# A change to a kernel

A Trainium2 kernel in Tile. Each change is traced through the code before it is run; then its result is given, and at the end why.

## The inputs

From the reference program:

~~~python
D_MODEL = 1024
BATCH = 1
SEQ = 256
DEPTH = 1
GRID_W = 64
CTX_LEN = 256
GLA_HEADS = 4
GLA_DK = 64
GLA_DV = 128
GLA_WIDTH = GLA_HEADS * GLA_DV
GATE_RANK = 16
GATE_NORMALIZER = 16.0
CHUNK = 64
POOL_WINDOWS = (2, 4, 8, 16)
POOL_GROUP = 128
POOL_WIDTH = POOL_GROUP * len(POOL_WINDOWS)
MIX_WIDTH = GLA_WIDTH + POOL_WIDTH
Q_COLS = GLA_HEADS * GLA_DK
K_COLS = GLA_HEADS * GLA_DK
V_COLS = GLA_WIDTH
G_COLS = GLA_WIDTH
A_COLS = 2 * GATE_RANK
P_COLS = POOL_WIDTH
OFF_K = Q_COLS
OFF_V = OFF_K + K_COLS
OFF_G = OFF_V + V_COLS
OFF_A = OFF_G + G_COLS
OFF_P = OFF_A + A_COLS
IN_COLS = OFF_P + P_COLS
N_GROUPS = 4
EXPERTS_PER_GROUP = 8
N_EXPERTS = N_GROUPS * EXPERTS_PER_GROUP
TOP_K_INNER = 2
D_EXPERT = 256
EPS = 1e-6
Q_BLOCK = 128
ROPE_THETA = 10000.0
GN_EPS = 1e-5
NEG_BIG = -1e30
A_HEADS = 8
A_HEAD_DIM = 64
IDX_HEADS = 8
IDX_DIM = 64
TOPK_MAX = 256
A_WIDTH = A_HEADS * A_HEAD_DIM
R_HEADS = 4
R_QK_DIM = 128
R_V_DIM = 256
R_WIDTH = R_HEADS * R_V_DIM
D_FF = 2816
def setup_inputs(seed=0):
    out = dict(first_inputs(seed))
    for name, value in second_inputs(seed + 1).items():
        if name != "x":
            out[name + "_2"] = value
    return out
def setup_inputs(seed=0):
    import zlib
    import numpy as np
    out = dict(_drawn_inputs(seed))
    spreads = {}
    factors = {'gla_norm_g': 2.784,
     'pool_scale': 3.337,
     'ffn1_norm_2': 4.737,
     'mix_norm_2': 2.789,
     'ret_gn_2': 6.997,
     'ffn2_norm_2': 5.49,
     'ple_norm_2': 8.0}
    for name, (base, spread) in spreads.items():
        noise = np.random.default_rng([zlib.crc32(name.encode()), seed]).standard_normal(out[name].shape)
        drawn = base * np.exp(spread * noise) if base else spread * noise
        out[name] = __import__('jax').numpy.asarray(drawn.astype(out[name].dtype))
    for name, factor in factors.items():
        out[name] = (out[name] * factor).astype(out[name].dtype)
    return out
~~~

## The kernel

This version passes the check below. Parts that the changes do not touch are left out, as marked.

~~~python
from contextlib import ExitStack, contextmanager
import numpy as np
import concourse.bass as bass
import concourse.tile as tile
from concourse import mybir
from concourse._compat import with_exitstack
F32 = mybir.dt.float32
F32R = mybir.dt.float32r
I32 = mybir.dt.int32
BF16 = mybir.dt.bfloat16
AF = mybir.ActivationFunctionType
ALU = mybir.AluOpType
AX = mybir.AxisListType
PSUM = bass.MemoryType.PSUM
P = 128
D = 1024
KD = 8
NE = 32
NU = 11
CAP = 32
NEG = -1e30
GONE = -3e38
TWO_PI_A = 6.28125
TWO_PI_B = float(np.float32(2 * np.pi - 6.28125))
TWO_PI_C = float(2 * np.pi - 6.28125 - float(np.float32(2 * np.pi - 6.28125)))
PI_SAFE = 3.1415925
def shape_constants():
# ... lines 28 to 30 left out
    blocks = [
# ... lines 32 to 34 left out
        np.concatenate([k // 64 == m[:, 0:32], k // 64 == m[:, 0:32] - 2, np.tile(np.arange(1, 33)[None, :], (P, 1)),
# ... lines 36 to 42 left out
    ]
    cst = np.stack(blocks, 1).astype(np.float32).reshape(P, -1)
    def window(n, w):
        lo = w // 2
        hi = w - 1 - lo
        i = np.arange(n)
        a, b = np.clip(i - lo, 0, n), np.clip(i + hi + 1, 0, n)
        mat = (i[None, :] >= a[:, None]) & (i[None, :] < b[:, None])
        return mat / (b - a)[:, None]
# ... lines 52 to 71 left out
def body(ctx: ExitStack, tc: tile.TileContext, I, out, dbg=None):
    nc = tc.nc
    mm = nc.tensor.matmul
    V, S, G = nc.vector, nc.scalar, nc.gpsimd
    cp = ctx.enter_context(tc.tile_pool(name="cp", bufs=1))
    xp = ctx.enter_context(tc.tile_pool(name="xp", bufs=1))
    gp4 = ctx.enter_context(tc.tile_pool(name="gp4", bufs=10))
    gp2 = ctx.enter_context(tc.tile_pool(name="gp2", bufs=7))
    gp1 = ctx.enter_context(tc.tile_pool(name="gp1", bufs=6))
    sp = ctx.enter_context(tc.tile_pool(name="sp", bufs=2))
    psa = ctx.enter_context(tc.tile_pool(name="psa", bufs=4, space=PSUM))
    psb = ctx.enter_context(tc.tile_pool(name="psb", bufs=4, space=PSUM))
    ends = {"left": ctx.enter_context(ExitStack()), "right": ctx.enter_context(ExitStack())}
    kinds, turn_of = {}, {}
    SHAPES = {"g4": ([P, 1024], F32), "raw": ([P, 2048], F32), "hi": ([P, 1024], F32R), "lo": ([P, 1024], F32R), "mw": ([P, 3, 2 * D], F32)}
    def weight_pools(side, *pools):
        ends[side].close()
        for kind in SHAPES:
            kinds[kind] = [x for x in kinds.get(kind, []) if x[0] != side]
            turn_of[kind] = 0
        for kind, bufs in pools:
            name = f"{kind}{side[0]}{sum(x[0] == side for x in kinds[kind])}"
            pool = ends[side].enter_context(tc.tile_pool(name=name, bufs=bufs, side=side, reuse_waits="tile"))
            kinds[kind] += [(side, pool)] * bufs
    def weight(kind, name=None, dt=None):
        of = kinds[kind]
        pool = of[turn_of[kind] % len(of)][1]
        turn_of[kind] += 1
        shape, dt0 = SHAPES[kind]
        return pool.tile(shape, dt or dt0, tag=kind, name=name or kind)
    def t4x(name, dt=F32):
        return weight("g4", name, dt)
    weight_pools("left", ("raw", 3), ("hi", 4), ("lo", 4), ("g4", 4))
    weight_pools("right", ("raw", 2), ("hi", 2), ("lo", 2))
    def acc():
        return psa.tile([P, 512], F32, tag="acc", name="acc")
    def bank():
        return psb.tile([P, 512], F32, tag="mm", name="mm")
    def small(n, name, bufs=2, dt=F32):
        return sp.tile([P, n], dt, tag=name, name=name, bufs=bufs)
    def t4(name, dt=F32):
        return gp4.tile([P, 1024], dt, tag="g4", name=name)
    def t2(name, dt=F32):
        return gp2.tile([P, 512], dt, tag="g2", name=name)
    def t1(name, dt=F32):
        return gp1.tile([P, 256], dt, tag="g1", name=name)
    def blocks(name, n, dt=F32, x=0):
        tiles = [(t4x if i < x else t4)(f"{name}{i}", dt).rearrange("p (a b) -> p a b", b=256) for i in range((n + 3) // 4)]
        return [tiles[k // 4][:, k % 4, :] for k in range(n)], tiles
    def blocks2(name, n, x=0):
        tiles = [(t4x if i < x else t4)(f"{name}{i}", F32R).rearrange("p (a i b) -> p a i b", a=2, i=2) for i in range(n // 2)]
        return [tiles[k // 2][:, k % 2] for k in range(n)]
    def show(name, ap):
        if dbg is not None and name in dbg:
            nc.sync.dma_start(dbg[name], ap)
    def v2(ap):
        return ap.rearrange("p (a b) -> p a b", a=2)
    def v4(ap):
        return ap.rearrange("p (a b) -> p a b", a=4)
    def load(src, a, b):
        t = weight("raw")
        v = t[:, : a * b].rearrange("p (a b) -> p a b", a=a)
        asked[:] = [nc.sync.dma_start(v, src)]
        return v
    asked = []
    behind = []
    @contextmanager
    def after(instructions):
        with ExitStack() as order:
            for i in instructions:
                order.enter_context(tc.issue_after(i.ins))
            yield
    def split(raw):
        a, b = raw.shape[1], raw.shape[2]
        hi = weight("hi")
        lo = weight("lo")
        h = hi[:, : a * b].rearrange("p (a b) -> p a b", a=a)
        l = lo[:, : a * b].rearrange("p (a b) -> p a b", a=a)
        with after(behind):
            split_act(h, l, raw)
        return h, l
    def kxn(w, k0, nk, c0, n):
        return load(w[k0 * P:(k0 + nk) * P, c0:c0 + n].rearrange("(k p) f -> p k f", p=P), nk, n)
    def split_act(hi, lo, src):
        S.copy(hi, src)
        return V.tensor_tensor(lo, src, hi.bitcast(F32), op=ALU.subtract)
    newton = []
    def rsqrt(ss, n, scale, eps, name, ss2=None):
# ... lines 160 to 185 left out
    def rms(xt):
        ss = small(2, "rmsss", 4)
        junk = gp2.tile([P, 1024], BF16, tag="g2", name="junk")
        for i in range(2):
            c = slice(i * 512, (i + 1) * 512)
            S.activation(junk[:, c], xt[:, c], AF.Square, accum_out=ss[:, i:i + 1])
        return rsqrt(ss[:, 0:1], 1, 1.0 / D, 1e-6, "rms", ss[:, 1:2])
    def row_bcast(dst, row, n):
        nc.sync.dma_start(dst, bass.AP(tensor=row.tensor, offset=row.offset, ap=[[0, P], [1, n]]))
        return dst
    cst = cp.tile([P, 4, P], F32, name="cst")
    ident, ones = cst[:, 0, :], cst[:, 1, :]
    iota, pow4, mine = cst[:, 3, 64:96], cst[:, 3, 96:107], cst[:, 3, 112:120]
    tri = t4("tri", F32R)[:, 0:640]
    LF, LB, SF, SB, AFW = (tri[:, i * P:(i + 1) * P] for i in range(5))
    csil = small(16, "csil", 1).rearrange("p (v k) -> p v k", v=2)
    for v, name in enumerate((I["c"][0], I["c_ctx"])):
        nc.scalar.dma_start(csil[:, v, :], name.rearrange("(p k) -> p k", k=KD))
    vrow = t1("vrow")[:20, :P]
    nc.scalar.dma_start(cst, I["cst"][:, 0:512].rearrange("p (a b) -> p a b", b=P))
    nc.scalar.dma_start(vrow[0:8, :], I["norm1_g"][0].rearrange("(k p) -> k p", p=P))
    nc.scalar.dma_start(vrow[8:12, :], I["pool_scale"][0].rearrange("(k p) -> k p", p=P))
    nc.scalar.dma_start(vrow[12:20, :], I["ret_gn_2"][0].rearrange("(k p) -> k p", p=P))
    b12 = t2("b12")[:12, :]
    nc.scalar.dma_start(b12, I["b_ada"][0].rearrange("(j n) -> j n", n=512))
    g2T = cp.tile([P, KD], F32, name="g2T")
    nc.scalar.dma_start(g2T.rearrange("p (b k) -> p b k", k=4), I["norm2_g"][0].rearrange("(b p k) -> p b k", p=P, k=4))
    xres = xp.tile([P, 2, D], F32, name="xres")
    xT2 = xp.tile([P, KD, 2, 256], F32R, name="xT2")
    xTh, xTl = xT2[:, :, 0, :], xT2[:, :, 1, :]
    cstr = cp.tile([P, 3, P], F32R, name="cstr")
    identr, onesr, strictr = (cstr[:, i, :] for i in range(3))
    CI = cp.tile([P, 2, 32], F32R, name="CI")
    vT = cp.tile([P, 20], F32, name="vT")
    sT = cp.tile([P, KD, 32], F32, name="sT")
    G.memset(sT, 0.0)
    S.activation(sT[:, :, 0:2], csil.rearrange("p v k -> p k v"), AF.Silu)
    ps = bank()
    nc.tensor.transpose(ps[:, :20], vrow, ident[:20, :20])
    V.tensor_copy(vT, ps[:, :20])
    V.tensor_copy(cstr, cst[:, 0:3, :])
    V.tensor_copy(CI, v2(cst[:, 3, 0:64]))
    g1T = vT[:, 0:8]
    pscT = vT[:, 8:12]
    rgnT = vT[:, 12:20]
    def tok_mm(pa, lhs, raw, n, starts, stops, kh, skip=(0, 0), k2s=(0, 1)):
        for k2 in k2s:
            hi, lo = split(raw[:, 2 * k2:2 * k2 + 2, :])
            for s, (h_, l_) in enumerate(lhs):
                for t in range(2):
                    c = slice(t * P, (t + 1) * P)
                    for kk in range(2):
                        k = 4 * kh + 2 * k2 + kk
                        o, z = pa[s][t][:, skip[s]:n], slice(skip[s], n)
                        mm(o, h_[k][:, c], hi[:, kk, z], start=k == starts, stop=False)
                        mm(o, l_[k][:, c], hi[:, kk, z], start=False, stop=False)
                        mm(o, h_[k][:, c], lo[:, kk, z], start=False, stop=k == stops)
    def tok_panel(lhs, w, c0, n, skip=(0, 0), between=None):
        pa = [(acc(), acc()) for _ in lhs]
        for kh in range(2):
            tok_mm(pa, lhs, kxn(w, 4 * kh, 4, c0, n), n, 0, KD - 1, kh, skip)
            if between:
                between()
        return pa
    def col_block(raw, x2, nk):
        hi, lo = split(raw)
        pb = bank()
        for k in range(nk):
            mm(pb, hi[:, k, :], x2[k], start=k == 0, stop=False, skip_group_check=True)
        for k in range(nk):
            mm(pb[:, 0:256], lo[:, k, :], x2[k][:, 0:256], start=False, stop=k == nk - 1, skip_group_check=True)
        return pb
    def halves(dst, pb):
        S.copy(dst, pb[:, 256:512])
        V.tensor_tensor(dst, dst, pb[:, 0:256], op=ALU.add)
    def down(w, nk, hh, hl, order=None, between=None):
        pa = [[acc() for _ in range(2)] for _ in range(2)]
        order = order or list(range(0, nk, 2))
        seq = [k + kk for k in order for kk in range(2)]
        def step(k, t, hi, lo, ns=(0, 1)):
            c = slice(t * P, (t + 1) * P)
            for n in ns:
                mm(pa[t][n], hh[k][:, c], hi[:, 0, n * 512:(n + 1) * 512], start=k == seq[0], stop=False)
            for n in ns:
                mm(pa[t][n], hl[k][:, c], hi[:, 0, n * 512:(n + 1) * 512], start=False, stop=False)
            for n in ns:
                mm(pa[t][n], hh[k][:, c], lo[:, 0, n * 512:(n + 1) * 512], start=False, stop=k == seq[-1])
        late = []
        for k0 in order:
            if between and k0 == order[len(order) // 2]:
                between()
            raw = kxn(w, k0, 2, 0, D)
            for kk in range(2):
                parts = split(raw[:, kk:kk + 1, :])
                step(k0 + kk, 0, *parts)
                if k0 + kk in seq[-4:]:
                    late.append((k0 + kk, parts))
                else:
                    step(k0 + kk, 1, *parts)
        for n in range(2):
            for k, parts in late:
                step(k, 1, *parts, ns=(n,))
        return pa
    def ffn_pair(wg, wu, c0, hh, hl, k0):
        rg, ru = kxn(wg, 0, 8, c0[0], 256), kxn(wu, 0, 8, c0[1], 256)
        for m in range(2):
            sg, su = t1("ffsg"), t1("ffsu")
            for dst, raw in ((sg, rg), (su, ru)):
                halves(dst, col_block(raw[:, :, m * P:(m + 1) * P], xT2_, KD))
            S.activation(sg, sg, AF.Silu)
            V.tensor_tensor(sg, sg, su, op=ALU.mult)
            split_act(hh[k0 + m], hl[k0 + m], sg)
    xTh_ = [xTh[:, k, :] for k in range(KD)]
    xTl_ = [xTl[:, k, :] for k in range(KD)]
    xT2_ = [xT2[:, k].rearrange("p i c -> p (i c)") for k in range(KD)]
    w_in = I["w_in"][0]
    w_ada = I["w_ada"][0].rearrange("(p k) f -> p k f", k=KD)
    def ada_half(b, k2):
        w = weight("raw").rearrange("p (j k f) -> p j k f", j=2, k=2)
        for j in range(2):
            nc.sync.dma_start(w[:, j], w_ada[:, 2 * k2:2 * k2 + 2, D * j + 512 * b:D * j + 512 * b + 512])
        return w
    halves_a = [ada_half(0, 0)]
    cin = [t4x("cin"), t4x("cin")]
    for t in range(2):
        nc.sync.dma_start(cin[t], I["ctx"][0, t * P:(t + 1) * P, :])
    halves_a.append(ada_half(0, 1))
    for t in range(2):
        nc.sync.dma_start(xres[:, t, :], I["x"][0, t * P:(t + 1) * P, :])
    halves_a += [ada_half(0, 2), ada_half(0, 3)]
    first = kxn(w_in, 0, 4, 0, 512)
    msel = small(4, "msel", 1).rearrange("p (j v) -> p j v", j=2)
    pairs = ident.rearrange("p (e j v) -> p e j v", e=2, j=2)[:, :, :, 0:2]
    V.tensor_tensor(msel, pairs[:, 0], pairs[:, 1], op=ALU.add)
    def ada_part(pa, w, k2):
        for kk in range(2):
            for j in range(2):
                i = 2 * kk + j
                mm(pa[32 * i:32 * i + 32, :], sT[:, 2 * k2 + kk, :], w[:, j, kk, :], start=k2 == 0,
                   stop=k2 == 3 and kk == 1, skip_group_check=True)
    gaT = [cp.tile([P, 4, 2], F32, name=f"gaT{b}") for b in range(2)]
    modT = [cp.tile([P, 4, 2, 2], F32, name=f"modT{b}") for b in range(2)]
    def ada_end(pa, b):
        for j in range(2):
            sel = ident[:12, 2 * j + b:2 * j + b + 1].to_broadcast([12, 32])
            mm(pa[32 * j:32 * j + 32, :], sel, b12, start=False, stop=True, skip_group_check=True)
        row = t2("modrow")
        S.copy(row, pa)
        pt = bank()
        for s in range(4):
            mm(pt[:, 4 * s:4 * s + 4], row[:, s * P:(s + 1) * P], msel.rearrange("p j v -> p (j v)"), start=True, stop=True)
        V.tensor_copy(modT[b], pt[:, 0:16].rearrange("p (s j v) -> p s j v", s=4, j=2))
        V.scalar_tensor_tensor(gaT[b], modT[b][:, :, 1, :], 1.0, g1T[:, 4 * b:4 * b + 4, None].to_broadcast([P, 4, 2]),
                               op0=ALU.add, op1=ALU.mult)
    def ada_wide(j):
        part = t4x("ada")
        G.memset(part, 0.0)
        nc.sync.dma_start(part[0:1, :], I["b_ada"][0:1, j * D:(j + 1) * D])
        return part
    def ada_step(part, j, k2):
        w = load(w_ada[:, 2 * k2:2 * k2 + 2, j * D:(j + 1) * D], 2, D)
        for kk in range(2):
            V.scalar_tensor_tensor(part, w[:, kk, :], sT[:, 2 * k2 + kk, 0:1], part, op0=ALU.mult, op1=ALU.add)
    def spread(part, add=None, mul=None):
        for n in range(2):
            c = slice(n * 512, (n + 1) * 512)
            pb = bank()
            mm(pb, ones, part[:, c], start=True, stop=True)
            if mul is None:
                S.copy(part[:, c], pb)
            else:
                V.scalar_tensor_tensor(part[:, c], pb, add, mul[:, c], op0=ALU.add, op1=ALU.mult)
    wa = t1("wa").rearrange("p (k f) -> p k f", f=32)
    wd = t2("wd")[:65, :]
    V.memset(wd, 0.0)
    def norm_T(src, name):
        xn = [t4("xn"), t4("xn")]
        dst, tiles = blocks(name, KD)
        rr = [rms(src[t]) for t in range(2)]
        for t in range(2):
            S.activation(xn[t], src[t], AF.Copy, scale=rr[t])
        for k2 in range(4):
            pb = bank()
            for kk in range(2):
                for t in range(2):
                    k = 2 * k2 + kk
                    nc.tensor.transpose(pb[:, kk * 256 + t * P: kk * 256 + (t + 1) * P],
                                        xn[t][:, k * P:(k + 1) * P], ident)
            V.tensor_copy(tiles[k2 // 2][:, 2 * (k2 % 2):2 * (k2 % 2) + 2, :], v2(pb))
        return dst, tiles
    cT, cTt = norm_T(cin, "cT")
    xT, xTt = norm_T([xres[:, 0, :], xres[:, 1, :]], "xT")
    cTh, cTht = blocks("cTh", KD, F32R)
    cTl, cTlt = blocks("cTl", KD, F32R)
    cL, xL = (cTh, cTl), (xTh_, xTl_)
    def modulate(b):
        for src, tiles, v, hs, ls in ((cT, cTt, 1, cTht, cTlt),
                                      (xT, xTt, 0, [xTh[:, 0:4, :], xTh[:, 4:8, :]], [xTl[:, 0:4, :], xTl[:, 4:8, :]])):
            for s in range(4):
                k = 4 * b + s
                V.tensor_scalar(src[k], src[k], gaT[b][:, s, v:v + 1], modT[b][:, s, 0, v:v + 1], op0=ALU.mult, op1=ALU.add)
            split_act(hs[b], ls[b], tiles[b])
            if v == 0:
                show(f"hT{b}", tiles[b])
    pa = bank()
    for k2 in range(4):
        ada_part(pa, halves_a[k2], k2)
    ada_end(pa, 0)
    modulate(0)
    halves_b = [ada_half(1, k2) for k2 in range(4)]
    nc.sync.dma_start(wa, w_in[:, 1536:1568].rearrange("(k p) f -> p k f", p=P))
    first = [first, kxn(w_in, 4, 4, 0, 512)]
    for i in range(2):
        for d in range(2):
            nc.sync.dma_start(wd[32 * i + 16 * d:32 * i + 16 * d + 16, 256 * d:256 * d + 256], I["w_decay"][0, d])
    nc.sync.dma_start(wd[64:65, :], I["b_decay"][0:1].rearrange("o d k -> o (d k)"))
    pq = [(acc(), acc()), (acc(), acc())]
    pa = bank()
    for k2 in range(2):
        tok_mm(pq, (cL, xL), first[0], 512, 0, KD - 1, 0, (256, 0), (k2,))
        ada_part(pa, halves_b[2 * k2], 2 * k2)
        ada_part(pa, halves_b[2 * k2 + 1], 2 * k2 + 1)
    ada_end(pa, 1)
    modulate(1)
    gsel = small(2, "gsel", 1)
    V.tensor_tensor(gsel, ident[:, 0:64:32], ident[:, 64:128:32], op=ALU.add)
    def gate_load():
        return [load(w_ada[:, k:k + 2, 5 * D:6 * D], 2, D) for k in (0, 4, 2, 6)]
    grow = cp.tile([P, 512], F32, name="grow")
    def gate_moe(ws_):
        pa = bank()
        for i in range(2):
            for kk in range(2):
                for kh in range(2):
                    for n in range(2):
                        j = 2 * kh + n
                        mm(pa[32 * j:32 * j + 32, :], sT[:, 4 * kh + 2 * i + kk, :],
                           ws_[2 * i + kh][:, kk, n * 512:(n + 1) * 512],
                           start=i == 0 and kk == 0, stop=i == 1 and kk == 1 and kh == 1, skip_group_check=True)
        for n in range(2):
            mm(pa[32 * n:32 * n + 32, :], ident[:12, 10 + n:11 + n].to_broadcast([12, 32]), b12, start=False, stop=True,
               skip_group_check=True)
        S.copy(grow, pa)
    tok_mm(pq, (cL, xL), first[1], 512, 0, KD - 1, 1, (256, 0))
    wah = weight("hi", "wah")[:, :512].rearrange("p (k f) -> p k f", k=KD)
    split_act(wah[:, :, 0:32], wah[:, :, 32:64], wa)
    aT = {}
    for s, (h_, l_) in (("c", cL), ("x", xL)):
        pb = bank()
        for k in range(KD):
            for w, x in ((wah, h_[k]), (wah[:, :, 0:32], l_[k]))[::1 if k == 0 else -1]:
                mm(pb[:w.shape[2], :256], w[:, k, :], x, start=k == 0 and x is h_[0], stop=k == KD - 1 and x is h_[k])
        t = t1("aT" + s)[:65, :]
        V.memset(t[64:65, :], 1.0)
        V.tensor_copy(t[0:64, :], pb[:64, :256])
        aT[s] = t
    tri0 = weight("raw")[:, 0:640]
    nc.sync.dma_start(tri0, I["cst"][:, 512:])
    S.copy(tri, tri0)
    la = [t4("la"), t4("la")]
    lt = [t4("lt"), t4("lt")]
    for i, s in enumerate("cx"):
        for t in range(2):
            pb = bank()
            c = slice(t * 512, (t + 1) * 512)
            mm(pb, aT[s][:, t * P:(t + 1) * P], wd, start=True, stop=True)
            last = S.activation(lt[i][:, c], pb, AF.Abs)
            V.tensor_scalar(la[i][:, c], pb, 0.0, None, op0=ALU.min)
    for i in range(2):
        with after([last]):
            last = S.activation(lt[i], lt[i], AF.Exp, scale=-1.0)
    for i in range(2):
        with after([last]):
            S.activation(lt[i], lt[i], AF.Ln, bias=1.0)
        V.tensor_tensor(la[i], la[i], lt[i], op=ALU.subtract)
    show("la", la[1])
    both = []
    for i in range(2):
        both.append((t4("lh", F32R), t4("ll", F32R)))
        split_act(*both[i], la[i])
    lac, lax = ([[x[:, t * 512:(t + 1) * 512] for x in both[i]] for t in range(2)] for i in range(2))
    def sums(o, terms):
        n = 2 * len(terms)
        for i, (mask, x, c) in enumerate((m, x, c) for m, both, c in terms for x in both):
            mm(o, mask, x[:, c], start=i == 0, stop=i == n - 1)
    wide = {}
    steps = [(j, k2) for j in (2, 3, 4) for k2 in range(4)]
    ada_share = iter((0, 1, 2, 2, 2, 2, 9, 9))
    def ada_some(n=None):
        for _ in range(next(ada_share) if n is None else n):
            if steps:
                j, k2 = steps.pop(0)
                if k2 == 0:
                    wide[j] = ada_wide(j)
                ada_step(wide[j], j, k2)
# ... lines 481 to 484 left out
    for t in range(2):
        S.copy(ck[:, t, :], pq[0][t][:, 256:512])
        S.copy(qk[:, t, :], pq[1][t])
    pv = tok_panel((cL, xL), w_in, 512, 512, (0, 0), ada_some)
    cv = v2(t4("cv"))
    v_ = v2(t4("v"))
    for t in range(2):
        S.copy(cv[:, t, :], pv[0][t])
        S.copy(v_[:, t, :], pv[1][t])
    show("qk", qk)
    ada_some(3)
    ek = t4("ek").rearrange("p (t d c) -> p t d c", t=2, d=2)
    F_, B_ = slice(0, 256), slice(256, 512)
# ... lines 498 to 519 left out
    dec = cp.tile([P, 2, 2, 4], F32, name="dec")
    pd = bank()
    sums(pd[:32, :], [(CI[:, t, :], lax[t], slice(0, 512)) for t in range(2)])
    drow = t2("drow")[:32, :]
    S.copy(drow, pd[:32, :])
    pd = bank()
    for u in range(4):
# ... lines 527 to 545 left out
    kbT = v4(t4("kbT"))
    for src, dst in ((eb, qbT), (enb, kbT)):
        for t in range(2):
            pb = bank()
            for u in range(4):
                nc.tensor.transpose(pb[:, u * P:(u + 1) * P], src[:, t, u // 2, (u % 2) * P:(u % 2) * P + P], ident)
            S.copy(dst[:, :, t * P:(t + 1) * P], v4(pb))
    gate_moe(gate_load())
    for d in range(2):
        for n in ((0, 1, 2) if d == 0 else (3, 2, 1)):
            r = slice((n % 2) * 64, (n % 2) * 64 + 64)
            pb = bank()
            for h in range(4):
                mm(pb[(h % 2) * 64:(h % 2) * 64 + 64, (h // 2) * P:(h // 2 + 1) * P],
                   est[r, n // 2, d, h * 64:(h + 1) * 64], v_[r, n // 2, h * P:(h + 1) * P],
                   start=True, stop=True)
            nn = n + 1 if d == 0 else n - 1
            for p2 in range(2):
# ... lines 564 to 566 left out
    for t in range(2):
        for d, mask in ((0, LF), (1, LB)):
# ... lines 569 to 571 left out
            for h in range(4):
                r = slice((h % 2) * 64, (h % 2) * 64 + 64)
                o = (pe, po)[h % 2][:, (h // 2) * P:(h // 2 + 1) * P]
                mm(o, kbT[r, 2 * d + h // 2, t * P:(t + 1) * P], qbT[r, 2 * d + h // 2, t * P:(t + 1) * P],
                   start=True, stop=True)
            w4 = w.rearrange("p (a b) c -> p a b c", b=2)
            for b, pb in ((0, pe), (1, po)):
                V.copy_predicated(w4[:, :, b, :], mask[:, None, :].to_broadcast([P, 2, P]).bitcast(I32),
                                  v2(pb[:, 0:256]))
        V.tensor_tensor(sc[t][0], sc[t][0], sc[t][1], op=ALU.add)
    catT, catt = blocks("catT", KD)
    cah, caht = blocks("cah", KD, F32R)
    cal, calt = blocks("cal", KD, F32R)
    pp = tok_panel((xL,), w_in, 1568, 512, (0, 0), ada_some)
    p_ = v2(t4("p_"))
    for t in range(2):
        S.copy(p_[:, t, :], pp[0][t])
    pm = load(I["poolmat"].rearrange("p (a b) -> p a b", b=256), 8, 256)
    wp = v4(t2("wp"))
    nc.sync.dma_start(wp, I["w_pool"][0].rearrange("g c d -> c g d"))
    mT = v4(t4("mT"))
    for g2 in range(2):
        pb = bank()
        for gi in range(2):
            g = 2 * g2 + gi
            for kt in range(2):
                mm(pb[:, gi * 256:(gi + 1) * 256], p_[:, kt, g * P:(g + 1) * P], pm[:, 2 * g + kt, :],
                   start=kt == 0, stop=kt == 1)
        S.copy(mT[:, 2 * g2:2 * g2 + 2, :], v2(pb))
    for g in range(4):
        pb = bank()
        mm(pb[:, :256], wp[:, g, :], mT[:, g, :], start=True, stop=True)
        S.activation(catT[4 + g], pb[:, :256], AF.Copy, scale=pscT[:, g:g + 1])
    split_act(caht[1], calt[1], catt[1])
    ada_some(16)
    gta, shm, gm = wide[2], wide[3], wide[4]
    experts = [list(range(3 * u, min(3 * u + 3, NE))) for u in range(NU)]
    wi, wo = {}, {}
    def unit_load(src, e, pieces=1):
        t = weight("mw")
        n = 2 * D // pieces
        for c in range(0, 2 * D, n):
            nc.sync.dma_start(t[:, :len(e), c:c + n], src[:, :, c:c + n])
        return t
    def unit_loads(u, some=3):
        e = experts[u]
        a, b = e[0], e[-1] + 1
        for h in range(2):
            if h < some and (u, h) not in wi:
                wi[u, h] = unit_load(I["w_expert_in"][0, a:b, 512 * h:512 * h + 512, :].rearrange(
                    "e (p k) f -> p e (k f)", k=4), e, 4 if u == NU - 1 and h == 1 else 1)
        if some > 2 and u not in wo:
            wo[u] = unit_load(I["w_expert_out"][0, a:b].rearrange("e (p k) f -> p e (k f)", k=2), e)
    def channels(k):
        return slice(512 * (k // 4) + k % 4, 512 * (k // 4) + 512, 4)
# ... lines 627 to 634 left out
    def columns():
        pb = bank()
        for i, part in enumerate((shm, gm)):
            for n in range(2):
                j = 32 * (2 * i + n)
                mm(pb[j:j + 32, :], ones[:, 0:32], part[:, n * 512:(n + 1) * 512], start=True, stop=True)
        row = t2("modrow")
        S.copy(row, pb)
        pb = bank()
        for k in range(4):
            nc.tensor.transpose(pb[:, k * P:(k + 1) * P], row[:, channels(k)], ident)
        cols = pb.rearrange("p (k j c) -> p c j k", j=4, c=32)
        V.tensor_copy(shT.rearrange("p (j k) -> p j k", j=2), cols[:, 0, 0:2])
# ... lines 648 to 650 left out
        for k in range(2):
            for j in range(4):
                mm(pb[32 * j:32 * j + 32, 0:40], shT[:, 2 * j + k:2 * j + k + 1].to_broadcast([P, 32]), wr[:, 2 * j + k, :],
                   start=k == 0, stop=k == 1)
        row = small(40, "brow", 1)
        V.tensor_scalar(row, pb[:, 0:40], 1.0 / 32.0, None, op0=ALU.mult)
        mm(pb[:, 64:104], ones, row, start=True, stop=True)
        V.tensor_copy(base, pb[:, 64:104])
        V.memset(base[:, 4:8], GONE)
# ... lines 660 to 663 left out
    for t in range(2):
        ss = small(4, "oss")
        junk = t1("ojunk")[:, :P]
        for h in range(4):
            c0 = 256 * t + (h // 2) * P
            o = (pe, po)[h % 2][:, c0:c0 + P]
            r = slice((h % 2) * 64, (h % 2) * 64 + 64)
            mm(o, sc[t][0][:, h, :], v_[:, t, h * P:(h + 1) * P], start=True, stop=False, skip_group_check=True)
            for d in range(2):
                for cc in range(2):
                    n = 2 * t + cc
                    mm(o[cc * 64:cc * 64 + 64, :], qbT[r, 2 * d + h // 2, n * 64:(n + 1) * 64],
                       stt[d][r, n, h // 2, :], start=False, stop=d == 1, skip_group_check=True)
            S.activation(junk, o, AF.Square, accum_out=ss[:, h:h + 1])
            oo.append(o)
        orr.append(rsqrt(ss, 4, 1.0 / P, 1e-6, "orm"))
    weight_pools("right", ("mw", 1))
    pg = tok_panel((xL,), w_in, 1024, 512, (0, 0), ada_some)
    def ahead():
        columns()
        with after(asked):
            unit_loads(0, 1)
    sg = v2(t4("sg"))
    glg = t1("glg")[:, :P]
    row_bcast(glg, I["gla_norm_g"][0], P)
    for t in range(2):
# ... lines 690 to 693 left out
        for h in range(4):
            V.scalar_tensor_tensor(o_sb[:, h, :], oo[4 * t + h], orr[t][:, h:h + 1], sg[:, t, h * P:(h + 1) * P],
                                   op0=ALU.mult, op1=ALU.mult)
            nc.tensor.transpose(pt[:, h * P:(h + 1) * P], o_sb[:, h, :], ident)
        S.copy(catt[0][:, :, t * P:(t + 1) * P], v4(pt))
    split_act(caht[0], calt[0], catt[0])
    show("cat0", catt[0])
    show("cat1", catt[1])
    po = down(I["w_out"][0], KD, cah, cal, (4, 6, 0, 2), ahead)
    lg40 = small(80, "lg", 1).rearrange("p (t f) -> p t f", t=2)
# ... lines 704 to 707 left out
    def x1_tile(t):
# ... lines 709 to 711 left out
        for n in range(2):
            c = slice(n * 512, (n + 1) * 512)
            V.tensor_tensor(om[:, c], po[t][n], gta[:, c], op=ALU.mult)
            V.tensor_tensor(xres[:, t, c], xres[:, t, c], om[:, c], op=ALU.add)
            for kk in range(4):
                k = 4 * n + kk
                nc.tensor.transpose(pbs[n][:, kk * P:(kk + 1) * P], xres[:, t, channels(k)], ident)
            S.copy(x1T[t][:, 4 * n:4 * n + 4, :], v4(pbs[n]))
        rr.append(rms(xres[:, t, :]))
        rr_last.append(newton[-1])
    def logits(t):
        pl = bank()
        for k in range(KD):
            mm(pl[:, 0:40], x1T[t][:, k, :], wr[:, k, :], start=k == 0, stop=k == KD - 1)
        V.scalar_tensor_tensor(lg40[:, t, :], pl[:, 0:40], rr[t], base, op0=ALU.mult, op1=ALU.add)
    def gather_parts(t):
        for h in range(2):
            c = slice(512 * h, 512 * h + 512)
            src = xres[:, t, c].rearrange("p (c k) -> p k c", k=4)
            S.activation(v4(xrh[:, t, c]), src, AF.Copy, scale=rr[t])
            V.scalar_tensor_tensor(v4(xrl[:, t, c]), src, rr[t], v4(xrh[:, t, c]).bitcast(F32), op0=ALU.mult,
                                   op1=ALU.subtract)
    gtm = t4("gtm")
    with tc.high_priority():
        x1_tile(0)
        logits(0)
    x1_tile(1)
    logits(1)
    gather_parts(0)
    def gate_spread(row):
        for n in range(2):
            pb = bank()
            mm(pb, gsel[:, n:n + 1].to_broadcast([P, P]), row, start=True, stop=True)
            S.copy(gtm[:, n * 512:(n + 1) * 512], pb)
    gate_spread(grow)
    show("x1", xres)
    weight_pools("left", ("mw", 1), ("mw", 2))
    turn_of["mw"] = len(wi)
# ... lines 750 to 752 left out
    def place(b):
# ... lines 754 to 758 left out
        for t in ((0, 1) if b == 0 else (slice(0, 2),)):
            shape = [P, n, 32] if b == 0 else [P, 2, n, 32]
            last = V.tensor_tensor(p4[:, t], (iota[:, None, :] if b == 0 else iota[:, None, None, :]).to_broadcast(shape),
                            s4[:, t, :, None].to_broadcast(shape), op=ALU.is_equal)
        places[b] = p4.rearrange("p t e s -> p t (e s)")
        xgs[b] = []
        return last
    def tops(src, n, name, then, dt=F32):
        w = src.shape[2]
        m8 = small(16, name + "m").rearrange("p (t n) -> p t n", t=2)
        wn = small(2 * w, name + "w", 1).rearrange("p (t n) -> p t n", t=2)
        k8 = small(16, name + "k").rearrange("p (t n) -> p t n", t=2)
        to = small(2 * w, name + "o", 1, dt).rearrange("p (t n) -> p t n", t=2)
        V.memset(k8, -GONE)
        for t in range(2):
            V.max(m8[:, t, :], src[:, t, :])
        V.tensor_copy(k8[:, :, 0:n], m8[:, :, 0:n])
        for t in range(2):
            V.match_replace(wn[:, t, :], k8[:, t, :], src[:, t, :], 2 * -GONE / 3)
        V.tensor_scalar(to, wn, 0.6 * -GONE, then[1], op0=then[0], op1=ALU.mult)
        return to, m8
# ... lines 780 to 784 left out
    pc = bank()
    mm(pc[:, 0:64], strictr, disp, start=True, stop=False, skip_group_check=True)
    mm(pc[:, 32:64], onesr, disp[:, 0, :], start=False, stop=False, skip_group_check=True)
    for t in range(2):
        mm(pc[:, 64:96], onesr, disp[:, t, :], start=False, stop=t == 1, skip_group_check=True)
    own = small(33, "own", 1).rearrange("p (u i) -> p u i", i=3)
    many = small(33, "many", 1)
# ... lines 792 to 814 left out
    with after([placed]):
        which = small(11, "which", 1)
        V.scalar_tensor_tensor(which, own[:, :, 2], 2.0, own[:, :, 1], op0=ALU.mult, op1=ALU.add)
        V.tensor_tensor(which, which, pow4, op=ALU.mult)
        ownsum = small(1, "ownsum")
        V.tensor_reduce(ownsum, which, axis=AX.X, op=ALU.add)
# ... lines 821 to 826 left out
        V.tensor_reduce(gp, e4, axis=AX.X, op=ALU.add)
        gate3 = cp.tile([P, 2, 33], F32, name="gate3")
# ... lines 829 to 833 left out
        V.tensor_tensor(gates, gates, dispf, op=ALU.mult)
        V.tensor_reduce(ws, gates, axis=AX.X, op=ALU.add)
        V.tensor_tensor(ws, ws, gp, op=ALU.mult)
# ... lines 837 to 840 left out
        V.tensor_tensor(many, many, limit, op=ALU.subtract)
        V.tensor_scalar(many, many, 0.0, None, op0=ALU.max)
# ... lines 843 to 847 left out
        V.tensor_copy(mosti, most)
        show("gates", gates)
        gate4 = small(88, "gate4", 1).rearrange("p (t u i) -> p t u i", t=2, i=4)
        gateu = gate3.rearrange("p t (u i) -> p t u i", i=3)
# ... lines 852 to 857 left out
        g3 = gsplit.rearrange("p t (e x) -> p t e x", x=2)
        split_act(g3[:, :, :, 0], g3[:, :, :, 1], gate4.rearrange("p t u i -> p t (u i)"))
    def beyond():
        over = nc.values_load(mosti[0:1, 0:1], min_val=0, max_val=256)
        with tc.If(over > 0):
            go = small(64, "go", 1).rearrange("p (t f) -> p t f", t=2)
            V.tensor_tensor(go, slot[:, :, 0:32], limit[:, None, 0:32].to_broadcast([P, 2, 32]), op=ALU.is_gt)
            V.tensor_tensor(go, go, gates, op=ALU.mult)
            h2T, _ = blocks("h2T", KD)
            for k in range(KD):
                pb = bank()
                for t in range(2):
                    for i, src in enumerate((xrh, xrl)):
                        mm(pb[:, t * P:(t + 1) * P], src[:, t, k * P:(k + 1) * P], identr, start=i == 0, stop=i == 1)
                S.activation(h2T[k], pb[:, 0:256], AF.Identity, bias=shT[:, k:k + 1], scale=gmT[:, k:k + 1])
            with tc.For_i(0, NE, 1) as e:
                excess = nc.values_load(loads[0:1, bass.ds(e, 1)], min_val=0, max_val=256)
                with tc.If(excess > 0):
                    e_in, e_out = I["w_expert_in"][0, bass.ds(e, 1)][0], I["w_expert_out"][0, bass.ds(e, 1)][0]
                    pair_ = [bank(), bank()]
# ... lines 878 to 888 left out
                    for m in range(2):
                        S.activation(ho[:, m, :], pair_[m][:, 0:256], AF.Silu)
                        V.tensor_tensor(ho[:, m, :], ho[:, m, :], pair_[m][:, 256:512], op=ALU.mult)
                    parts = [t4("part"), t4("part")]
                    for k in range(2):
                        nc.sync.dma_start(parts[k], e_out[k * P:(k + 1) * P, :])
                    for t in range(2):
                        for n in range(2):
                            pa = bank()
                            c = slice(n * 512, (n + 1) * 512)
                            for k in range(2):
                                mm(pa, ho[:, k, t * P:(t + 1) * P], parts[k][:, c], start=k == 0, stop=k == 1)
                            yo = t2("yo")
                            V.scalar_tensor_tensor(yo, pa, go[:, t, bass.ds(e, 1)], gtm[:, c], op0=ALU.mult, op1=ALU.mult)
                            V.tensor_tensor(xres[:, t, c], xres[:, t, c], yo, op=ALU.add)
    y = [(acc(), acc()), (acc(), acc())]
    def gather_mm(b, k2, pb, i, ts=(0, 1)):
        w = places[b].shape[2]
        for kk in range(2):
            k = 2 * k2 + kk
            for t in ts:
                mm(pb[:, kk * 256:kk * 256 + w], (xrh, xrl)[i][:, t, k * P:(k + 1) * P], places[b][:, t, :],
                   start=i == 0 and t == 0 and kk == 0, stop=i == 1 and t == 1, skip_group_check=True)
    def gather(b, k2, pb=None):
# ... lines 913 to 920 left out
        for kk in range(2):
# ... lines 922 to 932 left out
        V.tensor_reduce(gs, g8, axis=AX.X, op=ALU.add)
# ... lines 934 to 938 left out
    def tiles_of(q, w, c0):
        w = w[:, :, c0:c0 + 512]
        if q == NU - 1:
            return [w[:, 0], w[:, 0], w[:, 1], w[:, 1]]
        i = nc.s_assert_within((owner >> (2 * q)) & 3, 0, 2, skip_runtime_bounds_check_because=
                               "at most one of a unit's two bits is set: its second or its third expert is the owner")
        return [w[:, bass.ds(i, 1)]] + [w[:, i] for i in range(3)]
    def in_proj(st_, q, kh):
        if kh == 0:
            st_["hp"] = bank()
        for k2 in range(4):
            k = 4 * kh + k2
            for i, w in enumerate(tiles_of(q, wi[q, k // 4], (k % 4) * 512)):
                c = 128 * (q % 2) + 32 * i
                mm(st_["hp"][32 * i:32 * i + 32, :], xgs[q // 2][k // 4][:, k % 4, c:c + 32], w,
                   start=k == 0, stop=k == KD - 1, skip_group_check=True)
    def act(st_):
        sg = t1("esg")
        S.activation(sg, st_["hp"][:, 0:256], AF.Silu)
        V.scalar_tensor_tensor(sg, sg, st_["gs"], st_["hp"][:, 256:512], op0=ALU.mult, op1=ALU.mult)
        st_["sg"] = sg
    def turn(st_):
        tp = bank()
        for k in range(2):
            nc.tensor.transpose(tp[:, k * P:(k + 1) * P], st_["sg"][:, k:256:2], ident)
        st_["z"] = v2(t1("z"))
        V.tensor_copy(st_["z"], v2(tp[:, 0:256]))
    def out_proj(st_, q):
        oo = [bank(), bank()]
        for n in range(2):
            for k in range(2):
                for i, w in enumerate(tiles_of(q, wo[q], k * D + n * 512)):
                    r = slice(32 * i, 32 * i + 32)
                    mm(oo[n][r, :], st_["z"][:, k, r], w, start=k == 0, stop=k == 1, skip_group_check=True)
        st_["oo"] = oo
# ... lines 974 to 987 left out
    NB = (NU + 1) // 2
# ... lines 989 to 992 left out
        for k2 in range(4):
            gather_mm(0, k2, pbs[k2], 0, (t,))
    for k2 in range(4):
# ... lines 996 to 1044 left out
    weight_pools("left", ("raw", 5), ("hi", 6), ("lo", 6), ("g4", 4))
    def gain(row):
        return row_bcast(t4("gain"), row, D)
    def scaled(t, r, g):
        xn = t4("xn")
        for n in range(2):
            c = slice(n * 512, (n + 1) * 512)
            last = V.scalar_tensor_tensor(xn[:, c], xres[:, t, c], r, g[:, c], op0=ALU.mult, op1=ALU.mult)
        return xn, last
    def scaled_T(t, r, g, xn=None):
        xn = xn or scaled(t, r, g)[0]
        for n in range(2):
            pb = bank()
            for kk in range(4):
                k = 4 * n + kk
                nc.tensor.transpose(pb[:, kk * P:(kk + 1) * P], xn[:, k * P:(k + 1) * P], ident)
            c = (slice(None), slice(4 * n, 4 * n + 4), slice(t * P, (t + 1) * P))
            last = split_act(xTh[c], xTl[c], v4(pb))
        return last
    def by_tile(norm, raws, n, each=None):
# ... lines 1065 to 1067 left out
        parts, outs = [[] for _ in raws], [[None, None] for _ in raws]
        ahead = 2 if norm is None or len(norm) == 3 else 0
        def rest(a=ahead, b=None):
            for i, r in pieces[a:b]:
                parts[i].append(split(r))
# ... lines 1073 to 1111 left out
        return outs
    def residual_norm(pa, row):
        def pre(t):
            for n in range(2):
                c = slice(n * 512, (n + 1) * 512)
                last = V.scalar_tensor_tensor(xres[:, t, c], pa[t][n], 0.5, xres[:, t, c], op0=ALU.mult, op1=ALU.add)
            return last
        return pre, lambda t: rms(xres[:, t, :]), gain(row)
# ... lines 1120 to 1124 left out
        def each(t, o, c):
            S.activation(sgs[t], o[0][:, 0:256], AF.Silu)
            V.tensor_tensor(sgs[t], sgs[t], o[1][:, 0:256], op=ALU.mult)
        def finish(t):
            pt = bank()
            for m in range(2):
                nc.tensor.transpose(pt[:, m * P:(m + 1) * P], sgs[t][:, m * P:(m + 1) * P], ident)
            for m in range(2):
                tk = slice(t * P, (t + 1) * P)
                split_act(hh[m][:, tk], hl[m][:, tk], pt[:, m * P:(m + 1) * P])
# ... lines 1135 to 1145 left out
    def in_turn(engine, f, *args, **kw):
        with after(turns.setdefault(engine, [])):
            turns[engine] = [f(*args, **kw)]
    turns = {"v": [scattered]}
    def pre_x2(t):
        if t:
            return turns["v"][0]
        junk = gp2.tile([P, 1024], BF16, tag="g2", name="junk")
        def square(src, dst):
            in_turn("s", S.activation, junk[:, 0:512], src, AF.Square, accum_out=dst)
        V.tensor_tensor(xres[:, 0, 0:512], y[0][0], fng[:, 0:512], op=ALU.mult)
# ... lines 1157 to 1166 left out
    def scale_x2(t):
        w = small(1, "x2w")
        V.tensor_scalar(w, s1[t][:, 0:1], s1[t][:, 1:2], 1e-6, op0=ALU.add, op1=ALU.mult)
        V.tensor_scalar(w, w, s2[t][:, 0:1], 1e-12 * D, op0=ALU.add, op1=ALU.add)
        return rsqrt(s2[t][:, 1:2], 1, 1.0 / D, 0.0, "rms", w)
    pa = ffn((pre_x2, scale_x2, g_next, squares), I["ffn1_w_gate_2"][0], I["ffn1_w_up_2"][0], I["ffn1_w_down_2"][0])
# ... lines 1173 to 1178 left out
    posi = cp.tile([P, 2], I32, name="posi")
    nc.sync.dma_start(posi, I["positions_2"][0].rearrange("(t p) -> p t", p=P))
    inv = cp.tile([P, 96], F32, name="inv")
    row_bcast(inv, I["invfreq"], 96)
    posf = cp.tile([P, 2], F32, name="posf")
# ... lines 1184 to 1186 left out
    sin = cp.tile([P, 2, 96], F32, name="sin")
    cos = cp.tile([P, 2, 96], F32, name="cos")
# ... lines 1189 to 1197 left out
    V.tensor_tensor(cos, ang, kr, op=ALU.add)
# ... lines 1199 to 1204 left out
    pq = by_tile(norm, [[kxn(w2i, 4 * kh, 4, 640, 512) for kh in range(2)]], 512)[0]
    show("x3", xres)
    def rope(dst, src, t, heads, half):
        o = 0 if half == 32 else 32
        cb = cos[:, t, None, None, o:o + half].to_broadcast([P, heads, 2, half])
# ... lines 1210 to 1216 left out
        V.tensor_tensor(d4, s4, cb, op=ALU.mult)
# ... lines 1218 to 1220 left out
        V.tensor_tensor(d4[:, :, 1, :], d4[:, :, 1, :], tb, op=ALU.add)
    def rope_T(dst, pa, heads, half):
        for t in range(2):
            raw, rot = t2("zq"), t2("zr")
            S.copy(raw, pa[t])
            rope(rot, raw, t, heads, half)
            pb = bank()
            for u in range(4):
                nc.tensor.transpose(pb[:, u * P:(u + 1) * P], rot[:, u * P:(u + 1) * P], ident)
            S.copy(dst[:, :, t * P:(t + 1) * P], v4(pb))
    iqT, aqT = v4(t4("iqT")), v4(t4("aqT"))
    ikT = cp.tile([P, 256], F32, name="ikT")
    akT = cp.tile([P, 256], F32, name="akT")
    av = cp.tile([P, 2, 64], F32, name="av")
    iw = cp.tile([P, 2, 8], F32, name="iw")
# ... lines 1236 to 1334 left out
        pa = tok_panel((xL,), w2i, 2248 + 512 * n, 512)[0]
# ... lines 1336 to 1340 left out
    def retain_scores(h):
        rs = rss[h] = v2(t2("rs"))
        for jt in range(2):
            pb = bank()
            c = slice(jt * P, 256)
            mm(pb[:, c], rkT[:, h, jt * P:(jt + 1) * P], rqT[:, h, c], start=True, stop=True)
            V.tensor_tensor(rs[:, jt, c], pb[:, c], dmat[:, 4 * jt + h, c], op=ALU.mult)
# ... lines 1348 to 1363 left out
    def col_pair(w, c0, nk, x2):
        raw = kxn(w, 0, nk, c0, 256)
        cpr = v2(t2("cpr"))
        for m in range(2):
            halves(cpr[:, m, :], col_block(raw[:, :, m * P:(m + 1) * P], x2, nk))
        return cpr
    def pair(tiles, k2):
        return tiles[k2 // 2][:, 2 * (k2 % 2):2 * (k2 % 2) + 2, :]
    yr = blocks2("yr", KD, 4)
# ... lines 1373 to 1375 left out
    for k2 in range(4):
# ... lines 1377 to 1390 left out
        for m in range(2):
            split_act(yr[2 * k2 + m][:, 0, :], yr[2 * k2 + m][:, 1, :], sgr[:, m, :])
    def half_tanh(dst, src):
        S.activation(dst, src, AF.Tanh, scale=0.5)
    sga, sgat = blocks("sga", KD)
    sgb, sgbt = blocks("sgb", KD)
    for k2 in range(4):
        half_tanh(pair(sgat, k2), col_pair(w2i, 4296 + 256 * k2, KD, xT2_))
    for k2 in range(4):
# ... lines 1400 to 1402 left out
    for k2 in range(4):
# ... lines 1404 to 1406 left out
    for k2 in range(4):
# ... lines 1408 to 1410 left out
        V.tensor_tensor(g, g, a, op=ALU.add)
# ... lines 1412 to 1421 left out
    pa = ffn(norm, I["ffn2_w_gate_2"][0], I["ffn2_w_up_2"][0], I["ffn2_w_down_2"][0])
# ... lines 1423 to 1429 left out
    pa = down(I["w_ple_proj_2"][0], 2, [pph[:, 0, :], pph[:, 1, :]], [ppl[:, 0, :], ppl[:, 1, :]])
# ... lines 1431 to 1437 left out
    junk = gp2.tile([P, 1024], BF16, tag="g2", name="junk")
    def gated(t, ps, a, b, i):
        c = slice(a, b)
        half_tanh(gt[t][:, c], ps)
        V.scalar_tensor_tensor(gt[t][:, c], gt[t][:, c], 1.0, prj[t][:, c], op0=ALU.add, op1=ALU.mult)
        last = V.tensor_tensor(xres[:, t, c], xres[:, t, c], gt[t][:, c], op=ALU.add)
        S.activation(junk[:, c], xres[:, t, c], AF.Square, accum_out=fss[:, t, i:i + 1])
        return last
# ... lines 1446 to 1469 left out
    def end(t, c):
        V.scalar_tensor_tensor(gt[t][:, c], xres[:, t, c], rs[t], fg[:, c], op0=ALU.mult, op1=ALU.mult)
        nc.sync.dma_start(out[0, t * P:(t + 1) * P, c], gt[t][:, c])
    by_tile(None, [[kxn(I["w_ple_gate_2"][0], 4 * kh, 4, 512, 512) for kh in range(2)]], 512, finish)
_INS = [
# ... lines 1475 to 1480 left out
def kernel(**inputs):
# ... lines 1482 to 1489 left out
    for name, a in named.items():
        arrays[f"in_{name}_dram"] = a
        aps[name] = nc.dram_tensor(f"in_{name}_dram", a.shape, _mybir.dt.from_np(a.dtype), kind="ExternalInput").ap()
    o = nc.dram_tensor("out_0_dram", (1, 256, 1024), _mybir.dt.float32, kind="ExternalOutput").ap()
# ... lines 1494 to 1498 left out
~~~

## The check

Each version is built for the chip and then run in the instruction-level simulator with its race detector on. The run must end, and the outputs must be finite and agree with the reference within bounds. A version can fail by a data race, a semaphore race, a deadlock, NaN or inf, wrong values, a read of memory that it has not written, or a refusal by the build. The simulator fills memory that was never written with NaN and refuses most reads of bytes that still belong to an earlier tile. Tile gives a tile its slot at its first write; tiles of one tag take their slots in the order in which the code first writes them, while other ready work may be reordered; a deadlock over slots is found when the kernel is built.

## Change 1, to the kernel above

~~~diff
--- before.py
+++ after.py
@@ -321,8 +321,9 @@
         for kk in range(2):
             for j in range(2):
                 i = 2 * kk + j
-                mm(pa[32 * i:32 * i + 32, :], sT[:, 2 * k2 + kk, :], w[:, j, kk, :], start=k2 == 0,
-                   stop=k2 == 3 and kk == 1, skip_group_check=True)
+                last = mm(pa[32 * i:32 * i + 32, :], sT[:, 2 * k2 + kk, :], w[:, j, kk, :], start=k2 == 0,
+                          stop=k2 == 3 and kk == 1, skip_group_check=True)
+        return last
     gaT = [cp.tile([P, 4, 2], F32, name=f"gaT{b}") for b in range(2)]
     modT = [cp.tile([P, 4, 2, 2], F32, name=f"modT{b}") for b in range(2)]
     def ada_end(pa, b):
@@ -330,13 +331,14 @@
             sel = ident[:12, 2 * j + b:2 * j + b + 1].to_broadcast([12, 32])
             mm(pa[32 * j:32 * j + 32, :], sel, b12, start=False, stop=True, skip_group_check=True)
         row = t2("modrow")
-        S.copy(row, pa)
+        copied = S.copy(row, pa)
         pt = bank()
         for s in range(4):
             mm(pt[:, 4 * s:4 * s + 4], row[:, s * P:(s + 1) * P], msel.rearrange("p j v -> p (j v)"), start=True, stop=True)
         V.tensor_copy(modT[b], pt[:, 0:16].rearrange("p (s j v) -> p s j v", s=4, j=2))
         V.scalar_tensor_tensor(gaT[b], modT[b][:, :, 1, :], 1.0, g1T[:, 4 * b:4 * b + 4, None].to_broadcast([P, 4, 2]),
                                op0=ALU.add, op1=ALU.mult)
+        return copied
     def ada_wide(j):
         part = t4x("ada")
         G.memset(part, 0.0)
@@ -358,12 +360,14 @@
     wa = t1("wa").rearrange("p (k f) -> p k f", f=32)
     wd = t2("wd")[:65, :]
     V.memset(wd, 0.0)
-    def norm_T(src, name):
+    def normed(src):
         xn = [t4("xn"), t4("xn")]
-        dst, tiles = blocks(name, KD)
         rr = [rms(src[t]) for t in range(2)]
         for t in range(2):
             S.activation(xn[t], src[t], AF.Copy, scale=rr[t])
+        return xn
+    def turned(xn, name):
+        dst, tiles = blocks(name, KD)
         for k2 in range(4):
             pb = bank()
             for kk in range(2):
@@ -373,25 +377,25 @@
                                         xn[t][:, k * P:(k + 1) * P], ident)
             V.tensor_copy(tiles[k2 // 2][:, 2 * (k2 % 2):2 * (k2 % 2) + 2, :], v2(pb))
         return dst, tiles
-    cT, cTt = norm_T(cin, "cT")
-    xT, xTt = norm_T([xres[:, 0, :], xres[:, 1, :]], "xT")
+    cT, cTt = turned(normed(cin), "cT")
+    xn = normed([xres[:, 0, :], xres[:, 1, :]])
     cTh, cTht = blocks("cTh", KD, F32R)
     cTl, cTlt = blocks("cTl", KD, F32R)
     cL, xL = (cTh, cTl), (xTh_, xTl_)
-    def modulate(b):
-        for src, tiles, v, hs, ls in ((cT, cTt, 1, cTht, cTlt),
-                                      (xT, xTt, 0, [xTh[:, 0:4, :], xTh[:, 4:8, :]], [xTl[:, 0:4, :], xTl[:, 4:8, :]])):
-            for s in range(4):
-                k = 4 * b + s
-                V.tensor_scalar(src[k], src[k], gaT[b][:, s, v:v + 1], modT[b][:, s, 0, v:v + 1], op0=ALU.mult, op1=ALU.add)
-            split_act(hs[b], ls[b], tiles[b])
-            if v == 0:
-                show(f"hT{b}", tiles[b])
+    def modulate(b, v, src, tiles, hs, ls):
+        for s in range(4):
+            k = 4 * b + s
+            V.tensor_scalar(src[k], src[k], gaT[b][:, s, v:v + 1], modT[b][:, s, 0, v:v + 1], op0=ALU.mult, op1=ALU.add)
+        return split_act(hs[b], ls[b], tiles[b])
     pa = bank()
     for k2 in range(4):
-        ada_part(pa, halves_a[k2], k2)
-    ada_end(pa, 0)
-    modulate(0)
+        last = ada_part(pa, halves_a[k2], k2)
+    with after([last]):
+        xT, xTt = turned(xn, "xT")
+    copied = ada_end(pa, 0)
+    c_in = (1, cT, cTt, cTht, cTlt)
+    x_in = (0, xT, xTt, [xTh[:, 0:4, :], xTh[:, 4:8, :]], [xTl[:, 0:4, :], xTl[:, 4:8, :]])
+    behind[:] = [copied, modulate(0, *c_in)]
     halves_b = [ada_half(1, k2) for k2 in range(4)]
     nc.sync.dma_start(wa, w_in[:, 1536:1568].rearrange("(k p) f -> p k f", p=P))
     first = [first, kxn(w_in, 4, 4, 0, 512)]
@@ -403,10 +407,11 @@
     pa = bank()
     for k2 in range(2):
         tok_mm(pq, (cL, xL), first[0], 512, 0, KD - 1, 0, (256, 0), (k2,))
+        if k2 == 0:
+            behind[:] = [modulate(0, *x_in)]
         ada_part(pa, halves_b[2 * k2], 2 * k2)
         ada_part(pa, halves_b[2 * k2 + 1], 2 * k2 + 1)
-    ada_end(pa, 1)
-    modulate(1)
+    behind[:] = [ada_end(pa, 1), modulate(1, *c_in), modulate(1, *x_in)]
     gsel = small(2, "gsel", 1)
     V.tensor_tensor(gsel, ident[:, 0:64:32], ident[:, 64:128:32], op=ALU.add)
     def gate_load():
@@ -428,7 +433,9 @@
         S.copy(grow, pa)
     tok_mm(pq, (cL, xL), first[1], 512, 0, KD - 1, 1, (256, 0))
     wah = weight("hi", "wah")[:, :512].rearrange("p (k f) -> p k f", k=KD)
-    split_act(wah[:, :, 0:32], wah[:, :, 32:64], wa)
+    with after(behind):
+        split_act(wah[:, :, 0:32], wah[:, :, 32:64], wa)
+    behind[:] = []
     aT = {}
     for s, (h_, l_) in (("c", cL), ("x", xL)):
         pb = bank()
~~~

### Trace

1. The diff, hunk by hunk.
 - `ada_part` now returns its last `mm`. It touches the same `pa` bank and the same operands.
 - `ada_end` names `S.copy(row, pa)` as `copied` and returns it.
 - `norm_T` is cut into `normed` (two "g4" `xn` tiles, `rms`, ScalarE scaling) and `turned` (`blocks`, transposes into tag "mm" banks, `V.tensor_copy`).
 - The x transposes move behind the four `ada_part` calls, inside `with after([last])`. `modulate(b)` becomes `modulate(b, v, src, tiles, hs, ls)`, handles one stream per call and returns the subtract of `split_act`. The `show` call goes.
 - `behind` gets `[copied, modulate(0, *c_in)]`. In the `k2` loop, `modulate(0, *x_in)` is called after the first `tok_mm`. After the loop, `behind` holds `ada_end(pa, 1)` and both `modulate(1, ...)`.
 - `wah`'s split sits in `after(behind)`, then `behind` is emptied.

2. `last` in `ada_part`. The loop runs kk 0..1 and j 0..1, so the returned matmul is kk=1, j=1, i=3, on partitions 96 to 127 of `pa`. It is always bound. `start=k2 == 0` and the stop expression are unchanged. Nothing in the values moves here.

3. `copied`. `S.copy(row, pa)` is a ScalarE instruction, and `S.activation`'s and `V.tensor_tensor`'s results are used elsewhere in the same way, as in `last = S.activation(lt[i][:, c], pb, AF.Abs)` passed to `after`. `issue_after(i.ins)` adds an edge only from instructions on that instruction's own engine. The use is legal in form.

4. Can the "g4" tag, with 10 slots, jam under the new write order? By first writes: two `xn` for the context, two `cT`, two `xn` for x, then `xT` twice, then `cTh0` and `cTl0`, later `cTh1` and `cTl1`, later `tri`. The context's `xn` end with the transposes of `turned(normed(cin), "cT")`. The x `xn` end with the x transposes. At the point where `cTh0` is first written, live tiles are cT 2, xT 2 and at most two x `xn` tiles, so six. With `cTh` and `cTl` fully written this becomes at most cT 2 + xT 2 + 4 = 8, and `tri` makes at most 9. That fits 10, and nothing here waits on a later tile.

5. Do the PSUM banks jam? Tag "mm" has 4 slots. `pa` holds one while `turned(xn, "xT")` goes through four banks, each freed by its `V.tensor_copy`. Then `ada_end` takes `pt`. The x transposes wait for the last `ada_part` matmul, which does not depend on `xT`. No cycle closes.

6. Does `after([last])` turn any edge round? It holds TensorE instructions of `turned` behind `last`. The vector copies in that block get no edge, but they depend on the transposes. `last` comes earlier in the code, so the edge points forward.

7. `modulate(0, *c_in)`. For s = 0..3, k = s: `V.tensor_scalar` over `cT[k]` with `gaT[0][:, s, 1:2]`, both written by `ada_end(pa, 0)` above it. Then `split_act(cTht[0], cTlt[0], cTt[0])` writes channel blocks 0..3 of the context's parts. This is correct for the context.

8. Who writes the x parts before the first `tok_mm` reads them? The loop, first trip, k2 = 0:
 `tok_mm(pq, (cL, xL), first[0], 512, 0, KD - 1, 0, (256, 0), (k2,))`.
 In `tok_mm`, `for k2 in k2s` runs once with 0. `for s, (h_, l_) in enumerate(lhs)` takes s=0, `cL`, and s=1, `xL`. With kh = 0 the k values are 0 and 1. For s=1 the matmul reads `h_[0][:, c]`, which is `xTh[:, 0, 0:128]`, and `l_[0][:, c]`, which is `xTl[:, 0, 0:128]`.
 Both are views of `xT2`, declared by `xT2 = xp.tile([P, KD, 2, 256], F32R, name="xT2")`. The line that would write blocks 0..3 is `split_act(hs[b], ls[b], tiles[b])` within `modulate(0, *x_in)`.

9. The call order in the new code is:
 `tok_mm(pq, (cL, xL), first[0], ...)`, then `if k2 == 0: behind[:] = [modulate(0, *x_in)]`.
 So at k2 = 0 the x matmuls are issued in the code before `xTh[:, 0:4, :]` and `xTl[:, 0:4, :]` are written. Is there an earlier writer of `xT2`? The printed lines between its declaration and this loop hold none: `G.memset` goes to `sT`, `V.memset` to `wd`, `turned` writes `xT` (a "g4" tile), and `modulate(0, *c_in)` writes `cTh` and `cTl`. The split inside `tok_mm` writes weight tiles only. In the old code `modulate(0)` ran for both streams before the loop.

10. Could the scheduler move the writer ahead? Tile records dependencies from the traced order. A read followed by a later write of the same bytes becomes a write-after-read edge, so `modulate(0, *x_in)`'s `S.copy` has to wait for the matmuls at k = 0, 1. The order is thus fixed the wrong way round, and every schedule meets it. In the first trip the `after(behind)` edges only hold ScalarE and VectorE instructions inside `split`, and never hold the matmuls behind the x modulation.

11. Second trip, k2 = 1: k = 2, 3. `modulate(0, *x_in)` has by then been traced, and the reads are of written bytes. `first[1]` with kh = 1 covers k = 4..7, after `modulate(1, ...)` for both streams. The fault is confined to k = 0 and 1 for the x stream, four blocks of the high and low parts.

12. What is read? `xT2` is the tile's own memory in pool `xp`, with no write at all before. Its bytes hold the simulator's NaN fill, or the tile has no slot yet because a slot comes at the first write. Either way it is a read of memory that was never written, and the sums `pq[1]` would also be NaN.

13. The remaining places. `wah` split: `after(behind)` iterates three instructions, one ScalarE and two VectorE, all earlier in the code, so it points forward. `behind[:] = []` ends the ordering. `split`'s own use of `behind` in the k2 = 1 trip points to `modulate(0, *x_in)`, which is also earlier. The removed `show` lines matter only with `dbg`.

14. Weighing. The slots, banks and ordering edges close. One fault stands and is certain on every schedule: the first trip's x matmuls read `xTh` and `xTl` blocks 0 and 1 before their first writer. NaN in the accumulators would follow from the same read only if it were let through. The forecast is a read of never-written memory; a NaN report or a builder refusal of the same read is the lesser alternative.

Verdict before the run: it reads memory that it has not written, or goes out of bounds (chance of passing: 3 in 100).

### Result

The version read memory that it had not written, or went out of bounds.

~~~text
RuntimeError: Attempt to read data for sbuf tensor xT2_115 (id: 13) accessed memory that's uninitialized
~~~

## Trying a fix

Steps 8 to 10 found this fault: `xT2_115` is the tile behind `xTh` and `xTl`, read by the first `tok_mm`. The repair must trace `modulate(0, *x_in)` before the loop, while the first trip's splits stay behind the context alone.

~~~diff
--- before.py
+++ after.py
@@ -397,4 +397,5 @@
     x_in = (0, xT, xTt, [xTh[:, 0:4, :], xTh[:, 4:8, :]], [xTl[:, 0:4, :], xTl[:, 4:8, :]])
     behind[:] = [copied, modulate(0, *c_in)]
+    x_ready = modulate(0, *x_in)
     halves_b = [ada_half(1, k2) for k2 in range(4)]
     nc.sync.dma_start(wa, w_in[:, 1536:1568].rearrange("(k p) f -> p k f", p=P))
@@ -409,5 +410,5 @@
         tok_mm(pq, (cL, xL), first[0], 512, 0, KD - 1, 0, (256, 0), (k2,))
         if k2 == 0:
-            behind[:] = [modulate(0, *x_in)]
+            behind[:] = [x_ready]
         ada_part(pa, halves_b[2 * k2], 2 * k2)
         ada_part(pa, halves_b[2 * k2 + 1], 2 * k2 + 1)
~~~

Blocks 0 to 3 of both x parts are now written before any traced read, and blocks 4 to 7 already were. No tile is added: the ten g4 tiles up to `cTh0` and `cTl0` fit the 10 slots. The first trip's splits still follow `copied` and the context's subtract, and the second trip's follow `x_ready`, all traced earlier. The remaining risk is a slot or ordering jam from the new order, or a later fault that the early stop hid. Chance of passing: 88 in 100.

The patched version passed the check.

The pass confirms that tracing `modulate(0, *x_in)` before the loop cures the fault; the patched version was not run on a chip. No `after` edge is added. Given up is the code order that put the first trip's split and the context's matmuls ahead of the x modulation, though no edge makes them wait for it. "the second trip's follow `x_ready`" holds only for the split's subtract: `x_ready` is a VectorE instruction, so `S.copy` gets no edge.

## Why change 1 failed

The deciding rule comes from the code and Tile's tracking of traced accesses: a read traced before a write of the same bytes stays before it, so no schedule can mend it. In the kernel before the change, `modulate(0)` did both streams ahead of the loop, which protected the same `tok_mm`.

A chip would be harmed too, by the code (not run): those matmuls would put products of whatever bytes SBUF held there into `pq[1]`.

The trace in hindsight. The forecast before the first run was right. Steps 8 and 9 decided it, and step 10 closed the possibility of a reordering. Step 7 is wrong in one detail: `ada_end(pa, 0)` writes `gaT[0]` and `modT[0]`, but `cT[k]` is written by `turned(normed(cin), "cT")`; its conclusion is unaffected. Recounted: k values 0 and 1 in hi and lo give four blocks; `last` lies on partitions 96 to 127; 4 + 4 + 1 gives at most 9 of 10 "g4" slots. The result settles step 12's alternatives: the simulator reported the bytes as uninitialized, so the program was built and ran to that read. The patched version keeps the tiles and the edge of steps 4 to 6 and the `wah` ordering of step 13, and it passed. No second fault showed.

To carry over. When a change moves a producer call past code that may read its output, check that everything that the consumer reads was written before it in code order; where a loop is involved, as here, run the first trip by hand.
